# A change to a kernel

A Trainium2 kernel in Tile for eight cores. Each change is traced through the code before it is run; then its result is given, and at the end why.

## The inputs

From the reference program:

~~~python
D_MODEL = 1024
BATCH = 1
SEQ = 1024
DEPTH = 1
GRID_W = 64
N_HEADS_A = 8
HEAD_DIM = 64
W_ATTN = N_HEADS_A * HEAD_DIM
WIN_H = 8
WIN_W = 16
N_BLOCKS_B = 8
BLOCK_W = 64
W_LRU = N_BLOCKS_B * BLOCK_W
CONV_W = 4
C_LRU = 8.0
SPLITS = (W_ATTN, W_ATTN, W_ATTN, W_ATTN, W_LRU, W_LRU, D_MODEL, D_MODEL)
D_IN = sum(SPLITS)
ALPHA = (2 * DEPTH) ** 0.25
BETA = (8 * DEPTH) ** -0.25
LN_EPS = 1e-5
kernel_name = "hybrid_natten_rglru_deepnorm_encoder"
_drawn_inputs = setup_float32
def setup_float32(seed: int = 0) -> dict:
    key = jax.random.key(0)
    ks = jax.random.split(key, 16)
    f32 = jnp.float32
    D = D_MODEL
    x = jax.random.normal(ks[0], (BATCH, SEQ, D), f32)
    emb_ln_g = 1.0 + 0.01 * jax.random.normal(ks[1], (D,), f32)
    emb_ln_b = 0.01 * jax.random.normal(ks[2], (D,), f32)
    w_in = jax.random.normal(ks[3], (DEPTH, D, D_IN), f32) * D ** -0.5
    rpb = 0.1 * jax.random.normal(ks[4], (DEPTH, N_HEADS_A, 2 * WIN_H - 1, 2 * WIN_W - 1), f32)
    conv_w = jax.random.normal(ks[5], (DEPTH, CONV_W, W_LRU), f32) * CONV_W ** -0.5
    conv_b = 0.01 * jax.random.normal(ks[6], (DEPTH, W_LRU), f32)
    lru_gate_w = jax.random.normal(ks[7], (DEPTH, 2, 2, N_BLOCKS_B, BLOCK_W, BLOCK_W), f32) * BLOCK_W ** -0.5
    lru_gate_b = 0.01 * jax.random.normal(ks[8], (DEPTH, 2, 2, N_BLOCKS_B, BLOCK_W), f32)
    a_c = jax.random.uniform(ks[9], (DEPTH, 2, W_LRU), f32, 0.9, 0.999)
    a_base = a_c ** (1.0 / C_LRU)
    lru_lambda = jnp.log(a_base) - jnp.log1p(-a_base)
    w_branch_attn = jax.random.normal(ks[10], (DEPTH, W_ATTN, D), f32) * (W_ATTN ** -0.5) * BETA
    w_branch_lru = jax.random.normal(ks[11], (DEPTH, W_LRU, D), f32) * (W_LRU ** -0.5) * BETA
    b_merge = 0.01 * jax.random.normal(ks[12], (DEPTH, 2, D), f32)
    w_out = jax.random.normal(ks[13], (DEPTH, D, D), f32) * (D ** -0.5) * BETA
    ln_g = 1.0 + 0.01 * jax.random.normal(ks[14], (DEPTH, D), f32)
    ln_b = 0.01 * jax.random.normal(ks[15], (DEPTH, D), f32)
    return {"x": x, "emb_ln_g": emb_ln_g, "emb_ln_b": emb_ln_b, "w_in": w_in, "rpb": rpb,
            "conv_w": conv_w, "conv_b": conv_b, "lru_gate_w": lru_gate_w, "lru_gate_b": lru_gate_b,
            "lru_lambda": lru_lambda, "w_branch_attn": w_branch_attn, "w_branch_lru": w_branch_lru,
            "b_merge": b_merge, "w_out": w_out, "ln_g": ln_g, "ln_b": ln_b}
def setup_float32(seed=0):
    import zlib
    import numpy as np
    out = dict(_drawn_inputs(seed))
    spreads = {}
    factors = {'emb_ln_g': 5.257,
     'emb_ln_b': 4.091,
     'rpb': 8.0,
     'conv_b': 5.943,
     'lru_gate_b': 64.0,
     'w_branch_attn': 3.997,
     'b_merge': 35.963,
     'ln_g': 33.115,
     'ln_b': 32.956}
    for name, (base, spread) in spreads.items():
        noise = np.random.default_rng([zlib.crc32(name.encode()), seed]).standard_normal(out[name].shape)
        drawn = base * np.exp(spread * noise) if base else spread * noise
        out[name] = __import__('jax').numpy.asarray(drawn.astype(out[name].dtype))
    for name, factor in factors.items():
        out[name] = (out[name] * factor).astype(out[name].dtype)
    return out
def setup_inputs():
    return {k: jnp.asarray(v).astype(jnp.bfloat16) for k, v in setup_float32(0).items()}
~~~

## The kernel

This version passes the check below.

~~~python
import contextlib
import math
import ml_dtypes
import numpy as np
import concourse.bass as bass
import concourse.tile as tile
from concourse import mybir
from concourse.replica_groups import get_cc_xor_peer_info
F32 = mybir.dt.float32
BF = mybir.dt.bfloat16
ACT = mybir.ActivationFunctionType
OP = mybir.AluOpType
AX = mybir.AxisListType
ALPHA = 2.0 ** 0.25
EPS = 1e-5
BIG = -(2.0 ** 20)
S8 = ("core_a", "core_b", "hbm")
GROUPS = [list(range(8))]
def input_shard_spec():
    return {
        "rpb": (None, S8, None, None),
        "conv_w": (None, None, S8),
        "conv_b": (None, S8),
        "lru_gate_w": (None, None, None, S8, None, None),
        "lru_gate_b": (None, None, None, S8, None),
        "lru_lambda": (None, None, S8),
    }
def _mask_tables():
    rows, cols = 16, 64
    rs = np.clip(np.arange(rows) - 4, 0, 8)
    cs = np.clip(np.arange(cols) - 8, 0, 48)
    q = np.zeros((64, rows, cols), np.float32)
    k = np.zeros((64, rows, cols), np.float32)
    for a in range(9):
        q[a] = (rs == a)[:, None]
        kr = np.arange(rows)
        k[a] = np.where((kr >= a) & (kr < a + 8), 0.0, BIG)[:, None]
    for a in range(49):
        q[9 + a] = (cs == a)[None, :]
        kc = np.arange(cols)
        k[9 + a] = np.where((kc >= a) & (kc < a + 16), 0.0, BIG)[None, :]
    q = q.reshape(64, 2, 8, 4, 16)[:, :, ::-1, :, ::-1].transpose(0, 1, 3, 2, 4)
    return np.ascontiguousarray(q.reshape(64, 1024)).astype(ml_dtypes.bfloat16), k.reshape(64, 1024).astype(ml_dtypes.bfloat16)
def _route(arm, r, xor):
    p = get_cc_xor_peer_info(arm.logical, xor)
    return r ^ xor, p.peer_pid, p.peer_routing_id, p.peer_dma_mask
def _split_masks(routes):
    far = [i for i, t in enumerate(routes) if t[3] != 0xFFFF]
    near = [i for i, t in enumerate(routes) if t[3] == 0xFFFF]
    used = 0
    masks = [0] * len(routes)
    for i in far + near:
        n = 0
        for e in range(16):
            if n < 2 and (routes[i][3] >> e) & 1 and not (used >> e) & 1:
                masks[i] |= 1 << e
                used |= 1 << e
                n += 1
        assert n == 2
    return masks
def _ap(t, offset, dims):
    return bass.AP(t, offset, dims)
def kernel(tc, ins, outs):
    nc = tc.nc
    out = outs[0]
    x = ins["x"]
    w_in = ins["w_in"]
    ET = mybir.EngineType
    def hd(a):
        return a.tensor if isinstance(a, bass.AP) else a
    qm_np, km_np = _mask_tables()
    bf = ml_dtypes.bfloat16
    ident_d = nc.inline_tensor(np.eye(128).astype(bf), name="ident_c")
    qm_d = nc.inline_tensor(qm_np, name="qmask_c")
    km_d = nc.inline_tensor(km_np, name="kmask_c")
    sel = np.zeros((128, 2, 128), np.float32)
    sel[4:6, 0] = 1.0
    sel[64:128, 1, 0:64] = np.eye(64)
    sel_d = nc.inline_tensor(sel.reshape(128, 256).astype(bf), name="sel_c")
    pid = {}
    with contextlib.ExitStack() as es:
        cp = es.enter_context(tc.sbuf_pool(name="const", bufs=1))
        wk = es.enter_context(tc.sbuf_pool(name="work", bufs=2))
        wk4 = es.enter_context(tc.sbuf_pool(name="work4", bufs=4))
        pm = es.enter_context(tc.psum_pool(name="pmm", bufs=4))
        pt = es.enter_context(tc.psum_pool(name="ptr", bufs=3))
        pv = es.enter_context(tc.psum_pool(name="ppv", bufs=1))
        dp = es.enter_context(tc.tile_pool(name="dram", bufs=1, space=bass.MemoryType.DRAM))
        es.enter_context(tc.manual_schedule(engines={ET.PE, ET.Activation, ET.SP, ET.DVE}))
        def T(name, shape, dt=BF):
            return cp.tile(shape, dt, name=name)
        xall = T("xall", [128, 8, 1024])
        wr = T("wr", [128, 3, 8, 128])
        BASES = [2560, 2048, 512, 1024, 0, 1536]
        ident2 = T("ident2", [128, 128])
        ident = ident2[:, :]
        vecs = T("vecs", [32, 128])
        selt = T("selt", [128, 2, 128])
        def xload(t0, n):
            nc.sync.dma_start(xall[:, t0:t0 + n, :], x[0, t0 * 128:(t0 + n) * 128, :].rearrange("(i p) f -> p i f", p=128))
        def wslice(j):
            nc.sync.dma_start(wr[:, j // 2, :, 64 * (j % 2):64 * (j % 2) + 64], w_in[0].rearrange("(k p) c -> p k c", p=128)[:, :, bass.ds(pid["sp"] * 64 + BASES[j], 64)])
        xo = T("xo", [128, 1024])
        PAD = 160
        rpad = dp.tile([1, PAD * 2 + 465], BF, name="rpad")
        rph = ins["rpb"][0, 0].rearrange("a b -> (a b)").unsqueeze(0)
        rt = rpad[:, :]
        nc.sync.dma_start(ident2[:], ident_d[:, :])
        xload(0, 2)
        nc.sync.dma_start(vecs[0:8, :], ins["emb_ln_g"][:].rearrange("(k p) -> k p", p=128))
        nc.sync.dma_start(vecs[8:16, :], ins["emb_ln_b"][:].rearrange("(k p) -> k p", p=128))
        nc.sync.dma_start(vecs[16:32, :], ins["b_merge"][0].rearrange("t (k p) -> (t k) p", p=128))
        xload(2, 2)
        pid["sp"] = nc.sync.partition_id()
        for j in range(2):
            wslice(j)
        nc.sync.dma_start(xo[:], x[0, bass.ds(pid["sp"] * 128, 128), :])
        for j in range(2, 4):
            wslice(j)
        nc.sync.dma_start(selt[:], sel_d[:, :].rearrange("p (a b) -> p a b", a=2))
        for t in (4, 6):
            xload(t, 2)
        for j in range(4, 6):
            wslice(j)
        nc.sync.dma_start(rpad[:, PAD:PAD + 465], rph)
        nc.sync.dma_start(_ap(rt.tensor, rt.offset + 0, [[PAD + 465, 2], [1, PAD]]), _ap(rph.tensor, rph.offset, [[0, 2], [1, PAD]]))
        nc.scalar.preload_act_table_set("natural_log_exp_and_others")
        warm = T("warm", [128, 512])
        nc.vector.memset(warm[:], 0.0)
        epsc = T("epsc", [128, 4], F32)
        for c, val in enumerate((EPS, EPS / (ALPHA * ALPHA), 1e-30, math.log(0.5))):
            nc.vector.memset(epsc[:, c:c + 1], val)
        u2 = T("u2", [128, 1027])
        nc.gpsimd.memset(u2[:, 0:2], 0.0)
        nc.gpsimd.memset(u2[:, 1024:1027], 0.0)
        gw = T("gw", [128, 2, 128])
        nc.gpsimd.memset(gw[:], 0.0)
        bz = T("bz", [128, 8, 2])
        cw = T("cw", [128, 4])
        for d in range(2):
            nc.gpsimd.dma_start(cw[64 * d:64 * d + 64], _ap(hd(ins["conv_w"]), 0, [[1, 64], [64, 4]]), allow_slow_non_contiguous=True)
        lam = T("lam", [128, 1])
        nc.gpsimd.dma_start(lam[:], ins["lru_lambda"][0].rearrange("a c -> (a c)").unsqueeze(1))
        cb = T("cb", [128, 1])
        nc.gpsimd.dma_start(cb[:], _ap(hd(ins["conv_b"]), 0, [[0, 2], [1, 64], [1, 1]]), allow_slow_non_contiguous=True)
        gb = T("gb", [128, 2])
        qT = T("qT", [128, 1024])
        kT = T("kT", [128, 1024])
        def warmup(n):
            ps = pm.tile([128, 512], F32, name="mm")
            for _ in range(n):
                nc.tensor.matmul(ps[:], warm[:, 0:128], warm[:], start=True, stop=True)
        warmup(10)
        vT = T("vT", [128, 32], F32)
        vB = T("vB", [128, 16])
        hb = T("hb", [128, 16], F32)
        def vec_prep():
            vps = pm.tile([128, 32], BF, name="mm")
            nc.tensor.transpose(vps[:], vecs[:], ident[0:32, 0:32])
            nc.vector.tensor_copy(vB[:], vps[:, 0:16])
            nc.vector.tensor_copy(bz[:], vps[:, 0:16].rearrange("p (a k) -> p k a", a=2))
            nc.vector.tensor_copy(vT[:], vps[:])
            nc.vector.tensor_scalar(hb[:], vps[:, 16:32], 0.5, None, OP.mult)
        wrow = T("wrow", [128, 3, 128])
        wcol = T("wcol", [128, 3, 128])
        nc.gpsimd.memset(wcol[:], 0.0)
        def sums(cs):
            c0, n = cs[0], len(cs)
            ps = pm.tile([128, n, 2], F32, name="mm")
            for c in cs:
                for k in range(8):
                    nc.tensor.matmul(ps[:, c - c0, :], wr[:, c, k, :], bz[:, k, :], start=(k == 0), stop=(k == 7))
            cs_ = slice(c0, c0 + n)
            nc.vector.tensor_scalar(wcol[:, cs_, 0:2], ps[:, :, 0:1].broadcast_to([128, n, 2]), -1.0, None, OP.mult)
            nc.vector.scalar_tensor_tensor(wcol[:, cs_, 2:3], ps[:, :, 0:1], -1.0, wcol[:, cs_, 0:1], OP.mult, OP.subtract)
            nc.vector.tensor_copy(wcol[:, cs_, 3:4], ps[:, :, 1:2])
        def sums_t(cs):
            c0, n = cs[0], len(cs)
            pst = pm.tile([128, n, 128], BF, name="mm")
            for c in cs:
                nc.tensor.transpose(pst[:, c - c0, :], wcol[:, c, :], ident)
            nc.vector.tensor_copy(wrow[:, c0:c0 + n, :], pst[:])
        xT = T("xT", [128, 8, 1024])
        mvs = T("mvs", [128, 2], F32)
        rstd = T("rstd", [128, 1], F32)
        cols = T("cols", [128, 128])
        rowo = T("rowo", [32, 128])
        rows6 = T("rows6", [128, 1024])
        nc.gpsimd.memset(cols[:], 0.0)
        nc.gpsimd.memset(rows6[32:64, :], 0.0)
        nc.gpsimd.memset(rows6[64:128, :], 0.0)
        rsb = T("rsb", [128, 1024], F32)
        def stats_a():
            st = wk.tile([128, 2, 6], F32, name="st")
            for c in range(2):
                nc.vector.bn_stats(st[:, c, :], xo[:, c * 512:(c + 1) * 512])
            nc.vector.bn_aggr(mvs[:], st[:].rearrange("p a b -> p (a b)"))
            lv = wk.tile([128, 1], F32, name="lv")
            nc.scalar.activation(lv[:], mvs[:, 1:2], ACT.Ln, bias=epsc[:, 0:1])
            nc.scalar.activation(rstd[:], lv[:], ACT.Exp, scale=-0.5)
            nc.scalar.activation(cols[:, 3:4], lv[:], ACT.Exp, scale=0.5)
            nc.vector.tensor_copy(cols[:, 0:3:2], mvs[:, 0:1].broadcast_to([128, 2]))
            nc.vector.tensor_tensor(cols[:, 1:2], mvs[:, 0:1], cols[:, 0:1], OP.subtract)
        def stats_b():
            nc.vector.tensor_copy(cols[:, 4:5], rstd[:])
            nc.vector.tensor_tensor(cols[:, 5:6], rstd[:], cols[:, 4:5], OP.subtract)
            nc.vector.scalar_tensor_tensor(mvs[:, 1:2], mvs[:, 0:1], -1.0, rstd[:], OP.mult, OP.mult)
        def stats_send():
            ps = pm.tile([128, 128], BF, name="mm")
            nc.tensor.transpose(ps[:], cols[:], ident)
            nc.vector.tensor_copy(rowo[:], ps[0:32, :])
            with tc.collective(replica_groups=GROUPS, shared_outs=[rows6[0:32, :]], sems=1) as cc:
                (recv,) = cc.sems
                for arm in tc.SwitchCoreId([ET.Pool], n=128):
                    r = arm.logical % 8
                    routes = [_route(arm, r, xr) for xr in range(8)]
                    masks = _split_masks(routes)
                    cc.remote_dma_fused([
                        bass.RemoteDMATransfer(dma_engine_mask=m, src=rowo[:],
                                               dst=bass.Dst(rows6[0:32, r * 128:(r + 1) * 128], rid=rid, pnc=pnc, write_sem=recv.sem))
                        for (dst, pnc, rid, _), m in zip(routes, masks)])
                cc.wait_inc(recv, 16, acquire=[rows6[0:32, :]])
        ho = T("ho", [128, 8, 128])
        xn = T("xn", [128, 1024])
        def own_norm():
            nc.vector.tensor_scalar(xn[:], xo[:], rstd[:], mvs[:, 1:2], OP.mult, OP.add)
        def own_tr():
            tp = pm.tile([128, 8, 128], BF, name="mm")
            for k in range(8):
                nc.tensor.transpose(tp[:, k, :], xn[:, k * 128:(k + 1) * 128], ident)
            return tp
        def own_ev(tp, ks):
            for k in ks:
                nc.scalar.activation(ho[:, k, :], tp[:, k, :], ACT.Identity, scale=vT[:, k:k + 1], bias=vT[:, 8 + k:9 + k])
        def row_bc(hf):
            pb = pm.tile([128, 512], F32, name="mm")
            nc.tensor.matmul(pb[:], selt[:, 0, :], rows6[:, HS[hf]], start=True, stop=True)
            nc.scalar.activation(rsb[:, HS[hf]], pb[:], ACT.Copy)
        HS = [slice(0, 512), slice(512, 1024)]
        def tr_tiles():
            return [pt.tile([128, 2, 512], BF, name="tr") for _ in range(3)] + [pv.tile([128, 2, 512], BF, name="pv")]
        def tr_mm(trs, hf, kk, pr):
            for k2 in range(2):
                k = 2 * kk + k2
                for i in (2 * pr, 2 * pr + 1):
                    nc.tensor.transpose(trs[kk][:, k2, i * 128:(i + 1) * 128], xall[:, 4 * hf + i, k * 128:(k + 1) * 128], ident)
        def tr_ev(trs, hf, k, act):
            tr = trs[k // 2]
            if act:
                nc.scalar.activation(xT[:, k, HS[hf]], tr[:, k % 2, :], ACT.Copy, scale=vT[:, k:k + 1])
            else:
                nc.vector.tensor_scalar(xT[:, k, HS[hf]], tr[:, k % 2, :], vT[:, k:k + 1], None, OP.mult)
        def proj(hf, c, ps=None, ks=range(8)):
            if ps is None:
                ps = pm.tile([128, 512], F32, name="mm")
            for k in ks:
                nc.tensor.matmul(ps[:], wr[:, c, k, :], xT[:, k, HS[hf]], start=(k == 0), stop=False)
            return ps
        def proj_end(ps, hf, c):
            nc.tensor.matmul(ps[:], wrow[:, c, :], rows6[:, HS[hf]], start=False, stop=True)
        K0 = [0, 8, 24, 32]
        zb = T("zb", [64, 1024])
        szb = T("szb", [64, 1024])
        za = T("za", [128, 1024])
        sza = T("sza", [128, 1024])
        vN = T("vN", [128, 1024])
        vTt = T("vTt", [128, 4, 16, 32])
        def ev_u2(ps, hf):
            sl = HS[hf]
            nc.vector.tensor_tensor(u2[0:64, 2 + hf * 512:2 + hf * 512 + 512], ps[64:128, :], rsb[64:128, sl], OP.mult)
            nc.scalar.activation(u2[64:128, 1 + hf * 512:1 + hf * 512 + 512], u2[0:64, 2 + hf * 512:2 + hf * 512 + 512], ACT.Copy)
        def ev_zb(ps, hf):
            sl = HS[hf]
            nc.vector.tensor_tensor(zb[:, sl], ps[0:64, :], rsb[0:64, sl], OP.mult)
            nc.scalar.activation(szb[:, sl], zb[:, sl], ACT.Tanh, scale=0.5)
            nc.gpsimd.tensor_tensor(szb[:, sl], szb[:, sl], zb[:, sl], OP.mult)
            nc.gpsimd.tensor_tensor(szb[:, sl], szb[:, sl], zb[:, sl], OP.add)
        def ev_k(ps, hf):
            sl = HS[hf]
            nc.vector.scalar_tensor_tensor(kT[0:64, sl], ps[0:64, :], 0.125, rsb[0:64, sl], OP.mult, OP.mult)
        def ev_v(ps, hf):
            sl = HS[hf]
            nc.vector.tensor_tensor(vN[64:128, sl], ps[64:128, :], rsb[64:128, sl], OP.mult)
            vn3 = vN[:, :].rearrange("p (r c) -> p r c", c=64)
            for g in range(4):
                nc.gpsimd.tensor_copy(vTt[64:128, g, 8 * hf:8 * hf + 8, :], vn3[64:128, 8 * hf:8 * hf + 8, K0[g]:K0[g] + 32])
        def ev_q(ps, hf):
            sl = HS[hf]
            src = ps[0:64, :].rearrange("p (r g c) -> p r g c", g=4, c=16)[:, ::-1, :, ::-1]
            rsv = rsb[0:64, sl].rearrange("p (r g c) -> p r g c", g=4, c=16)[:, ::-1, :, ::-1]
            dst = qT[0:64, sl].rearrange("p (g r c) -> p r g c", g=4, c=16)
            nc.vector.tensor_tensor(dst, src, rsv, OP.mult)
        def ev_za(ps, hf):
            sl = HS[hf]
            nc.vector.tensor_tensor(za[64:128, sl], ps[64:128, :], rsb[64:128, sl], OP.mult)
        def silu_a(hf):
            sl = HS[hf]
            nc.scalar.activation(sza[64:128, sl], za[64:128, sl], ACT.Tanh, scale=0.5)
            nc.gpsimd.tensor_tensor(sza[64:128, sl], sza[64:128, sl], za[64:128, sl], OP.mult)
            nc.gpsimd.tensor_tensor(sza[64:128, sl], sza[64:128, sl], za[64:128, sl], OP.add)
        lsm = T("lsm", [128, 6], F32)
        gbh = T("gbh", [128, 2], F32)
        cbf = T("cbf", [128, 1], F32)
        dg = T("dg", [128, 2, 2, 64])
        def lru_consts_act():
            nc.scalar.activation(lsm[:, 0:1], lam[:], ACT.Abs)
            nc.scalar.activation(lsm[:, 1:2], lsm[:, 0:1], ACT.Exp, scale=-1.0)
            nc.scalar.activation(lsm[:, 2:3], lsm[:, 1:2], ACT.Ln, bias=1.0)
        def lru_consts():
            nc.vector.tensor_scalar(lsm[:, 3:4], lam[:], -1.0, 0.0, OP.mult, OP.max)
            nc.vector.tensor_tensor(lsm[:, 3:4], lsm[:, 3:4], lsm[:, 2:3], OP.add)
            nc.vector.tensor_scalar(lsm[:, 4:5], lsm[:, 3:4], -4.0, None, OP.mult)
            nc.vector.tensor_scalar(lsm[:, 5:6], lsm[:, 3:4], 4.0, None, OP.mult)
            nc.vector.tensor_scalar(gbh[:], gb[:], 0.5, None, OP.mult)
            nc.vector.tensor_copy(cbf[:], cb[:])
            for d in range(2):
                bc = [64, 2, 2, 64]
                nc.gpsimd.tensor_tensor(dg[64 * d:64 * d + 64], ident[64 * d:64 * d + 64, 64 * d:64 * d + 64].unsqueeze(1).unsqueeze(1).broadcast_to(bc),
                                        cw[64 * d:64 * d + 64, d:4:2].unsqueeze(2).unsqueeze(3).broadcast_to(bc), OP.mult)
        uc = T("uc", [128, 1024])
        tr_ = T("th_r", [128, 1024], F32)
        ti = T("th_i", [128, 1024], F32)
        la = T("la", [128, 1024], F32)
        lq = T("lq", [128, 1024], F32)
        lm = T("lm", [128, 1024], F32)
        hh = T("hh", [128, 1024])
        hl = T("hl", [128, 1], F32)
        def lru_conv(hf):
            ps = pt.tile([128, 512], F32, name="tr")
            for j in range(2):
                nc.tensor.matmul(ps[:], dg[:, j, :, :].rearrange("p a b -> p (a b)"), u2[:, hf * 512 + 2 * j:hf * 512 + 2 * j + 512], start=(j == 0), stop=(j == 1))
            if hf == 0:
                nc.vector.tensor_scalar(uc[0:64, HS[hf]], ps[0:64, :], cbf[0:64, :], None, OP.add)
                nc.vector.tensor_scalar(uc[64:128, HS[1 - hf]], ps[64:128, ::-1], cbf[64:128, :], None, OP.add)
            else:
                nc.scalar.activation(uc[0:64, HS[hf]], ps[0:64, :], ACT.Identity, bias=cbf[0:64, :])
                nc.scalar.activation(uc[64:128, HS[1 - hf]], ps[64:128, ::-1], ACT.Identity, bias=cbf[64:128, :])
        def lru_gate(c, g, dst):
            ps = pt.tile([128, 512], F32, name="tr")
            nc.tensor.matmul(ps[:], gw[:, g, :], uc[:, HS[c]], start=True, stop=True)
            nc.scalar.activation(dst[:, HS[c]], ps[:], ACT.Tanh, scale=0.5, bias=gbh[:, g:g + 1])
        def lru_b(c):
            sl = HS[c]
            nc.scalar.activation(la[:, sl], tr_[:, sl], ACT.Exp, scale=lsm[:, 4:5], bias=lsm[:, 4:5])
            nc.scalar.activation(lq[:, sl], tr_[:, sl], ACT.Tanh, scale=lsm[:, 5:6], bias=lsm[:, 5:6])
            nc.gpsimd.tensor_tensor(lm[:, sl], la[:, sl], la[:, sl], OP.mult)
        def lru_i(c):
            sl = HS[c]
            nc.vector.scalar_tensor_tensor(ti[:, sl], ti[:, sl], 1.0, uc[:, sl], OP.add, OP.mult)
        def lru_m(c):
            sl = HS[c]
            nc.vector.scalar_tensor_tensor(lm[:, sl], lm[:, sl], 1.0, lq[:, sl], OP.add, OP.mult)
        def lru_sq(c):
            sl = HS[c]
            nc.scalar.activation(lm[:, sl], lm[:, sl], ACT.Ln, bias=epsc[:, 2:3])
            nc.scalar.activation(lm[:, sl], lm[:, sl], ACT.Exp, scale=0.5, bias=epsc[:, 3:4])
        def lru_x(c):
            sl = HS[c]
            if c == 0:
                nc.gpsimd.memset(lm[:, 0:1], 0.5)
            nc.gpsimd.tensor_tensor(ti[:, sl], ti[:, sl], lm[:, sl], OP.mult)
        def lru_scan(c):
            sl = HS[c]
            init = 0.0 if c == 0 else hl[:, 0:1]
            nc.vector.tensor_tensor_scan(hh[:, sl], la[:, sl], ti[:, sl], init, OP.mult, OP.add)
            if c == 0:
                nc.vector.tensor_copy(hl[:], hh[:, 511:512])
        yt = T("yt", [128, 1024])
        def lru_y(hf):
            sl = HS[hf]
            ps = pm.tile([128, 512], F32, name="mm")
            nc.tensor.matmul(ps[:], ident, hh[:, sl], start=True, stop=False)
            nc.tensor.matmul(ps[:], selt[:, 1, :], hh[:, HS[1 - hf]][:, ::-1], start=False, stop=True)
            nc.vector.scalar_tensor_tensor(yt[0:64, sl], ps[0:64, :], 0.25 / ALPHA, szb[:, sl], OP.mult, OP.mult)
        KIND = [0, 1, 1, 2]
        bias = T("bias", [128, 6, 384])
        ub = dp.tile([3, 16, 23 * 32], BF, name="ub")
        def late_small_loads():
            q = nc.gpsimd
            for d in range(2):
                q.dma_start(gb[64 * d:64 * d + 64], _ap(hd(ins["lru_gate_b"]), 128 * d, [[1, 64], [64, 2]]), allow_slow_non_contiguous=True)
            for d in range(2):
                q.dma_start(gw[64 * d:64 * d + 64, :, 64 * d:64 * d + 64],
                            ins["lru_gate_w"][0, d, :, 0].rearrange("g d e -> d g e"))
        wg = T("wg", [128, 8, 2048])
        wb = T("wb", [128, 4, 1024])
        wa = T("wa", [128, 4, 1024])
        wo = T("wo", [128, 8, 1024])
        lngb = T("lngb", [128, 2, 1024])
        def bulk_loads():
            q = nc.sync
            q.dma_start(qT[64:128, :], qm_d[:, :])
            q.dma_start(kT[64:128, :], km_d[:, :])
            ut = ub[:, :, :]
            for s in range(3):
                q.dma_start(ub[s].rearrange("p (r j) -> p r j", j=32),
                            _ap(rt.tensor, rt.offset + PAD - 4 * 31 - 8 * s, [[1, 16], [31, 23], [1, 32]]))
            def wgl(c):
                q.dma_start(wg[:, :, c * 512:(c + 1) * 512],
                            w_in[0].rearrange("(k p) c -> p k c", p=128)[:, :, 3072 + c * 512:3072 + (c + 1) * 512])
            wgl(0)
            for R in range(2):
                for s in range(3):
                    q.dma_start(bias[:, R * 3 + s, :],
                                _ap(ut.tensor, ut.offset + s * 16 * 736 + (4 - 4 * R) * 32, [[32, 8], [736, 16], [1, 384]]))
            for c in range(1, 4):
                wgl(c)
            q.dma_start(wb[:], ins["w_branch_lru"][0].rearrange("(j p) n -> p j n", p=128))
            q.dma_start(wa[:], ins["w_branch_attn"][0].rearrange("(j p) n -> p j n", p=128))
            q.dma_start(wo[:], ins["w_out"][0].rearrange("(k p) n -> p k n", p=128))
            q.dma_start(lngb[:, 0, :], _ap(hd(ins["ln_g"]), 0, [[0, 128], [1, 1024]]))
            q.dma_start(lngb[:, 1, :], _ap(hd(ins["ln_b"]), 0, [[0, 128], [1, 1024]]))
        va = T("va", [128, 4, 4, 128])
        nc.gpsimd.memset(va[:, :, :, 0:64], 0.0)
        k3 = kT[:, :].rearrange("p (r c) -> p r c", c=64)
        z3 = sza[:, :].rearrange("p (r c) -> p r c", c=64)
        y3 = yt[:, :].rearrange("p (r c) -> p r c", c=64)
        def v_tr():
            vps2 = pt.tile([128, 4, 4, 64], BF, name="tr")
            for rc in range(4):
                for g in range(4):
                    nc.tensor.transpose(vps2[:, rc, g, :], vTt[64:128, g, 4 * rc:4 * rc + 4, :].rearrange("p r c -> p (r c)"), ident[64:128, 64:128])
            nc.vector.tensor_copy(va[:, :, :, 64:128], vps2[:])
        def att_s(R, g):
            ps = pm.tile([128, 384], F32, name="mm")
            qs = slice(R * 512 + g * 128, R * 512 + g * 128 + 128)
            nc.tensor.matmul(ps[:], qT[:, qs], k3[:, 4 * R:4 * R + 12, K0[g]:K0[g] + 32], start=True, stop=False)
            nc.tensor.matmul(ps[:], ident, bias[:, R * 3 + KIND[g], :], start=False, stop=True)
            mx = wk4.tile([128, 1], F32, name="mx")
            nc.vector.tensor_reduce(mx[:], ps[:], AX.X, OP.max, negate=True)
            p = wk4.tile([128, 384], BF, name="p")
            sm = wk4.tile([128, 1], F32, name="sm")
            nc.scalar.activation(p[:], ps[:], ACT.Exp, bias=mx[:], accum_out=sm[:])
            return p, sm
        def att_n(pair):
            p, sm = pair
            rv = wk4.tile([128, 1], F32, name="rv")
            nc.vector.reciprocal(rv[:], sm[:])
            nc.vector.tensor_scalar(p[:], p[:], rv[:], None, OP.mult)
            return p
        def att_t(R, g, p, act=False):
            tp = pt.tile([128, 3, 128], BF, name="tr")
            for c in range(3):
                nc.tensor.transpose(tp[:, c, :], p[:, c * 128:(c + 1) * 128], ident)
            pT = wk4.tile([128, 3, 128], BF, name="pT")
            if act:
                nc.scalar.activation(pT[:], tp[:], ACT.Copy)
            else:
                nc.vector.tensor_copy(pT[:], tp[:])
            return pT
        def att_v(R, g, pT, po):
            for c in range(3):
                nc.tensor.matmul(po[:, g, :], va[:, R + c, g, :], pT[:, c, :], start=(c == 0), stop=(c == 2))
        def att_out(R, po):
            for g in range(4):
                nc.vector.scalar_tensor_tensor(y3[64:128, 8 * R:8 * R + 8, 16 * g:16 * g + 16],
                                               po[64:128, g, ::-1].rearrange("p (r c) -> p r c", c=16), 0.25 / ALPHA,
                                               z3[64:128, 8 * R:8 * R + 8, 16 * g:16 * g + 16], OP.mult, OP.mult)
        sg = T("sg", [128, 16, 128])
        gps = {}
        def gate_mm(mc):
            if mc % 4 == 0:
                gps[mc // 4] = pt.tile([128, 4, 128], F32, name="tr") if mc // 4 == 2 else pm.tile([128, 4, 128], F32, name="mm")
            ps = gps[mc // 4]
            for k in range(8):
                nc.tensor.matmul(ps[:, mc % 4, :], wg[:, k, mc * 128:(mc + 1) * 128], ho[:, k, :], start=(k == 0), stop=(k == 7))
        def gate_act(b4):
            for m in range(4):
                mc = b4 * 4 + m
                nc.scalar.activation(sg[:, mc, :], gps[b4][:, m, :], ACT.Tanh, scale=0.5, bias=hb[:, mc:mc + 1])
        ybr = T("ybr", [128, 4, 128])
        yar = T("yar", [128, 4, 128])
        def send(cc, src, p0, dst_t, ranks, sem):
            for arm in tc.SwitchCoreId([ET.Pool], n=128):
                r = arm.logical % 8
                routes = [_route(arm, r, xr) for xr in range(8)]
                masks = _split_masks(routes)
                cc.remote_dma_fused([
                    bass.RemoteDMATransfer(dma_engine_mask=m, src=src[p0:p0 + 64, d * 128:(d + 1) * 128],
                                           dst=bass.Dst(dst_t[64 * (r % 2):64 * (r % 2) + 64, r // 2, :], rid=rid, pnc=pnc, write_sem=sem.sem))
                    for (d, pnc, rid, _), m in zip(routes, masks) if d in ranks])
        bps = {}
        def branch_b(hb2):
            pb = pm.tile([128, 4, 128], F32, name="mm")
            for m in range(4):
                mc = hb2 * 4 + m
                for j in range(4):
                    nc.tensor.matmul(pb[:, m, :], wb[:, j, mc * 128:(mc + 1) * 128], ybr[:, j, :], start=(j == 0), stop=(j == 3))
            bps[hb2] = pb
        def branch_m(hb2):
            t2 = cp.tile([128, 4, 128], F32, name=f"t2_{hb2}")
            nc.vector.scalar_tensor_tensor(t2[:], sg[:, 8 + hb2 * 4:12 + hb2 * 4, :], 1.0, bps[hb2][:], OP.add, OP.mult)
            bps[hb2] = t2
        mT = T("mT", [128, 8, 128])
        def branch_a(hb2):
            pa = pm.tile([128, 4, 128], F32, name="mm")
            for m in range(4):
                mc = hb2 * 4 + m
                for j in range(4):
                    nc.tensor.matmul(pa[:, m, :], wa[:, j, mc * 128:(mc + 1) * 128], yar[:, j, :], start=(j == 0), stop=(j == 3))
            t1 = wk.tile([128, 4, 128], F32, name="t1")
            nc.vector.scalar_tensor_tensor(t1[:], sg[:, hb2 * 4:hb2 * 4 + 4, :], 1.0, pa[:], OP.add, OP.mult)
            nc.vector.tensor_tensor(mT[:, hb2 * 4:hb2 * 4 + 4, :], t1[:], bps[hb2][:], OP.add)
        trs = tr_tiles()
        for kk in range(4):
            tr_mm(trs, 0, kk, 0)
        vec_prep()
        warmup(3)
        late_small_loads()
        bulk_loads()
        for kk in range(4):
            tr_mm(trs, 0, kk, 1)
        for k in (0, 1, 4, 5, 7):
            tr_ev(trs, 0, k, False)
        for k in (2, 3, 6):
            tr_ev(trs, 0, k, True)
        stats_a()
        pz0 = proj(0, 0)
        stats_b()
        sums([0])
        stats_send()
        own_norm()
        lru_consts_act()
        nc.scalar.preload_act_table_set("exp_and_others")
        pk0 = proj(0, 1, None, range(4))
        op_ = own_tr()
        own_ev(op_, range(8))
        proj(0, 1, pk0, range(4, 8))
        sums([1])
        lru_consts()
        trs = tr_tiles()
        for pr in range(2):
            for kk in range(4):
                tr_mm(trs, 1, kk, pr)
        for k in (0, 1):
            tr_ev(trs, 1, k, False)
        for k in (2, 3, 6):
            tr_ev(trs, 1, k, True)
        sums_t([0, 1])
        for k in (4, 5, 7):
            tr_ev(trs, 1, k, False)
        row_bc(0)
        proj_end(pz0, 0, 0)
        proj_end(pk0, 0, 1)
        row_bc(1)
        pz1 = proj(1, 0)
        ev_u2(pz0, 0)
        proj_end(pz1, 1, 0)
        sums([2])
        ev_u2(pz1, 1)
        ev_zb(pz0, 0)
        pq0 = proj(0, 2, None, range(4))
        sums_t([2])
        proj(0, 2, pq0, range(4, 8))
        proj_end(pq0, 0, 2)
        ev_zb(pz1, 1)
        ev_k(pk0, 0)
        lru_conv(0)
        lru_conv(1)
        ev_v(pk0, 0)
        pk1 = proj(1, 1)
        proj_end(pk1, 1, 1)
        ev_q(pq0, 0)
        ev_za(pq0, 0)
        ev_k(pk1, 1)
        tiles = [(R, g) for R in range(2) for g in range(4)]
        ps_, pts, pns = {}, {}, {}
        lru_gate(0, 0, tr_)
        lru_gate(0, 1, ti)
        ps_[0] = att_s(*tiles[0])
        ev_v(pk1, 1)
        lru_i(0)
        pq1 = proj(1, 2, None, range(4))
        pns[0] = att_n(ps_[0])
        ps_[1] = att_s(*tiles[1])
        lru_gate(1, 0, tr_)
        lru_gate(1, 1, ti)
        proj(1, 2, pq1, range(4, 8))
        proj_end(pq1, 1, 2)
        lru_b(0)
        v_tr()
        pos_ = [pv.tile([128, 4, 128], F32, name="pv"), None]
        with tc.collective(replica_groups=GROUPS, shared_outs=[ybr[:], yar[:]], sems=2) as cc:
            sb_, sa_ = cc.sems
            for i in range(8):
                pts[i] = att_t(*tiles[i], pns[i])
                if i + 2 < 8:
                    ps_[i + 2] = att_s(*tiles[i + 2])
                if i + 1 < 8:
                    pns[i + 1] = att_n(ps_[i + 1])
                if i > 0:
                    att_v(*tiles[i - 1], pts[i - 1], pos_[tiles[i - 1][0]])
                if i == 0:
                    ev_q(pq1, 1)
                    lru_b(1)
                elif i == 1:
                    lru_i(1)
                    ev_za(pq1, 1)
                    silu_a(0)
                    silu_a(1)
                    nc.scalar.preload_act_table_set("natural_log_exp_and_others")
                elif i == 2:
                    lru_m(0)
                    lru_sq(0)
                    lru_m(1)
                elif i == 3:
                    lru_sq(1)
                    lru_x(0)
                elif i == 4:
                    nc.scalar.preload_act_table_set("exp_and_others")
                    lru_x(1)
                    att_out(0, pos_[0])
                    send(cc, yt, 64, yar, range(0, 4), sa_)
                    pos_[1] = pv.tile([128, 4, 128], F32, name="pv")
                elif i == 5:
                    lru_scan(0)
                    gate_act(0)
                elif i == 6:
                    lru_scan(1)
                    gate_act(1)
                elif i == 7:
                    gate_act(2)
                    lru_y(0)
                    lru_y(1)
                    send(cc, yt, 0, ybr, range(8), sb_)
                    cc.wait_inc(sb_, 16, acquire=[ybr[:]])
                for mc in range(2 * i, 2 * i + 2):
                    if mc < 12:
                        gate_mm(mc)
            att_v(*tiles[7], pts[7], pos_[1])
            att_out(1, pos_[1])
            send(cc, yt, 64, yar, range(4, 8), sa_)
            cc.wait_inc(sa_, 16, acquire=[yar[:]])
            for mc in range(12, 16):
                gate_mm(mc)
            gate_act(3)
            branch_b(0)
            branch_b(1)
            branch_m(0)
            branch_m(1)
        nc.scalar.preload_act_table_set("natural_log_exp_and_others")
        branch_a(0)
        branch_a(1)
        fin = T("fin", [128, 1024])
        st2 = T("st2", [128, 3, 6], F32)
        parts = [(0, 512), (512, 768), (768, 1024)]
        pos = [pm.tile([128, c1 - c0], F32, name="mm") for c0, c1 in parts]
        for pi, (c0, c1) in enumerate(parts):
            for kc in range(c0 // 128, c1 // 128):
                nc.tensor.matmul(pos[pi][:, kc * 128 - c0:kc * 128 - c0 + 128], ho[:, kc, :], ident, start=(kc * 128 == c0), stop=False, skip_group_check=True)
        for kh in range(2):
            for pi, (c0, c1) in enumerate(parts):
                for k in range(4 * kh, 4 * kh + 4):
                    nc.tensor.matmul(pos[pi][:], mT[:, k, :], wo[:, k, c0:c1], start=False, stop=(k == 7), skip_group_check=True)
        for pi in range(3):
            nc.vector.bn_stats(st2[:, pi, :], pos[pi][:])
        mv2 = T("mv2", [128, 2], F32)
        nc.vector.bn_aggr(mv2[:], st2[:].rearrange("p a b -> p (a b)"))
        rs2 = T("rs2", [128, 1], F32)
        nmr = T("nmr", [128, 1], F32)
        tn = T("tn", [128, 512], F32)
        t1b = T("t1b", [128, 512])
        nc.scalar.activation(rs2[:], mv2[:, 1:2], ACT.Ln, bias=epsc[:, 1:2])
        nc.scalar.activation(rs2[:], rs2[:], ACT.Exp, scale=-0.5)
        for n in range(2):
            sl = slice(256 * n, 256 * n + 256)
            nc.vector.scalar_tensor_tensor(tn[:, sl], pos[0][:, sl], mv2[:, 0:1], lngb[:, 0, sl], OP.subtract, OP.mult)
            if n == 0:
                nc.vector.scalar_tensor_tensor(nmr[:], mv2[:, 0:1], -1.0, rs2[:], OP.mult, OP.mult)
            nc.vector.scalar_tensor_tensor(fin[:, sl], tn[:, sl], rs2[:], lngb[:, 1, sl], OP.mult, OP.add)
        for pi in (1, 2):
            nc.scalar.activation(t1b[:, 256 * (pi - 1):256 * pi], pos[pi][:], ACT.Identity, scale=rs2[:], bias=nmr[:])
        nc.vector.tensor_tensor(t1b[:], t1b[:], lngb[:, 0, HS[1]], OP.mult)
        nc.vector.tensor_tensor(fin[:, HS[1]], t1b[:], lngb[:, 1, HS[1]], OP.add)
        ga = xall
        FS = [slice(0, 256), slice(256, 512), slice(512, 1024)]
        with tc.collective(replica_groups=GROUPS, shared_outs=[ga[:]], sems=6) as cc:
            for arm in tc.SwitchCoreId([mybir.EngineType.Pool], n=128):
                r = arm.logical % 8
                if r == 0:
                    cc.wait_entry_barrier(synchronizes=[ga[:]])
                    for n in range(3):
                        cc.wait_inc(cc.sems[2 * n], 3 * 16, acquire=[ga[:, 1:4, FS[n]]])
                        cc.wait_inc(cc.sems[2 * n + 1], 4 * 8, acquire=[ga[:, 4:8, FS[n]]])
                else:
                    _, pnc, rid, mask = _route(arm, r, r)
                    for n in range(3):
                        cc.remote_dma(ga[:, r, FS[n]], fin[:, FS[n]], remote_sem=cc.sems[2 * n + (r >= 4)], pid=pnc, routing_id=rid, dma_engine_mask=mask)
        o3 = out[0].rearrange("(r p) f -> p r f", p=128)
        for arm in tc.SwitchCoreId([mybir.EngineType.SP], n=128):
            if arm.logical % 8 == 0:
                for n in range(3):
                    nc.sync.dma_start(o3[:, 0, FS[n]], fin[:, FS[n]])
                    nc.sync.dma_start(o3[:, 1:4, FS[n]], ga[:, 1:4, FS[n]])
                    nc.sync.dma_start(o3[:, 4:8, FS[n]], ga[:, 4:8, FS[n]])
~~~

## The check

Each version is built for the chip and then run in the instruction-level simulator with its race detector on. The run must end, and the outputs must be finite and agree with the reference within bounds. A version can fail by a data race, a semaphore race, a deadlock, NaN or inf, wrong values, a read of memory that it has not written, or a refusal by the build. The simulator fills memory that was never written with NaN and refuses most reads of bytes that still belong to an earlier tile. Tile gives a tile its slot at its first write; tiles of one tag take their slots in the order in which the code first writes them, while other ready work may be reordered; a deadlock over slots is found when the kernel is built.

## Change 1, to the kernel above

~~~diff
--- before.py
+++ after.py
@@ -280,7 +280,7 @@
             nc.vector.scalar_tensor_tensor(kT[0:64, sl], ps[0:64, :], 0.125, rsb[0:64, sl], OP.mult, OP.mult)
         def ev_v(ps, hf):
             sl = HS[hf]
-            nc.vector.tensor_tensor(vN[64:128, sl], ps[64:128, :], rsb[64:128, sl], OP.mult)
+            nc.vector.scalar_tensor_tensor(vN[64:128, sl], ps[64:128, :], 0.25 / ALPHA, rsb[64:128, sl], OP.mult, OP.mult)
             vn3 = vN[:, :].rearrange("p (r c) -> p r c", c=64)
             for g in range(4):
                 nc.gpsimd.tensor_copy(vTt[64:128, g, 8 * hf:8 * hf + 8, :], vn3[64:128, 8 * hf:8 * hf + 8, K0[g]:K0[g] + 32])
@@ -329,12 +329,8 @@
             ps = pt.tile([128, 512], F32, name="tr")
             for j in range(2):
                 nc.tensor.matmul(ps[:], dg[:, j, :, :].rearrange("p a b -> p (a b)"), u2[:, hf * 512 + 2 * j:hf * 512 + 2 * j + 512], start=(j == 0), stop=(j == 1))
-            if hf == 0:
-                nc.vector.tensor_scalar(uc[0:64, HS[hf]], ps[0:64, :], cbf[0:64, :], None, OP.add)
-                nc.vector.tensor_scalar(uc[64:128, HS[1 - hf]], ps[64:128, ::-1], cbf[64:128, :], None, OP.add)
-            else:
-                nc.scalar.activation(uc[0:64, HS[hf]], ps[0:64, :], ACT.Identity, bias=cbf[0:64, :])
-                nc.scalar.activation(uc[64:128, HS[1 - hf]], ps[64:128, ::-1], ACT.Identity, bias=cbf[64:128, :])
+            nc.scalar.activation(uc[0:64, HS[hf]], ps[0:64, :], ACT.Identity, bias=cbf[0:64, :])
+            nc.scalar.activation(uc[64:128, HS[1 - hf]], ps[64:128, ::-1], ACT.Identity, bias=cbf[64:128, :])
         def lru_gate(c, g, dst):
             ps = pt.tile([128, 512], F32, name="tr")
             nc.tensor.matmul(ps[:], gw[:, g, :], uc[:, HS[c]], start=True, stop=True)
@@ -452,15 +448,14 @@
             for c in range(3):
                 nc.tensor.matmul(po[:, g, :], va[:, R + c, g, :], pT[:, c, :], start=(c == 0), stop=(c == 2))
         def att_out(R, po):
-            for g in range(4):
-                nc.vector.scalar_tensor_tensor(y3[64:128, 8 * R:8 * R + 8, 16 * g:16 * g + 16],
-                                               po[64:128, g, ::-1].rearrange("p (r c) -> p r c", c=16), 0.25 / ALPHA,
-                                               z3[64:128, 8 * R:8 * R + 8, 16 * g:16 * g + 16], OP.mult, OP.mult)
+            nc.vector.tensor_tensor(y3[64:128, 8 * R:8 * R + 8, :].rearrange("p r (g c) -> p g r c", c=16),
+                                    po[64:128, :, ::-1].rearrange("p g (r c) -> p g r c", c=16),
+                                    z3[64:128, 8 * R:8 * R + 8, :].rearrange("p r (g c) -> p g r c", c=16), OP.mult)
         sg = T("sg", [128, 16, 128])
         gps = {}
         def gate_mm(mc):
             if mc % 4 == 0:
-                gps[mc // 4] = pt.tile([128, 4, 128], F32, name="tr") if mc // 4 == 2 else pm.tile([128, 4, 128], F32, name="mm")
+                gps[mc // 4] = pm.tile([128, 4, 128], F32, name="mm")
             ps = gps[mc // 4]
             for k in range(8):
                 nc.tensor.matmul(ps[:, mc % 4, :], wg[:, k, mc * 128:(mc + 1) * 128], ho[:, k, :], start=(k == 0), stop=(k == 7))
@@ -510,58 +505,57 @@
         bulk_loads()
         for kk in range(4):
             tr_mm(trs, 0, kk, 1)
-        for k in (0, 1, 4, 5, 7):
+        for k in (0, 1, 4, 5):
             tr_ev(trs, 0, k, False)
-        for k in (2, 3, 6):
+        for k in (2, 3, 6, 7):
             tr_ev(trs, 0, k, True)
         stats_a()
         pz0 = proj(0, 0)
         stats_b()
-        sums([0])
+        pk0 = proj(0, 1, None, range(6))
         stats_send()
+        proj(0, 1, pk0, range(6, 8))
         own_norm()
         lru_consts_act()
         nc.scalar.preload_act_table_set("exp_and_others")
-        pk0 = proj(0, 1, None, range(4))
+        sums([0, 1])
         op_ = own_tr()
         own_ev(op_, range(8))
-        proj(0, 1, pk0, range(4, 8))
-        sums([1])
         lru_consts()
         trs = tr_tiles()
         for pr in range(2):
             for kk in range(4):
                 tr_mm(trs, 1, kk, pr)
-        for k in (0, 1):
-            tr_ev(trs, 1, k, False)
-        for k in (2, 3, 6):
+        sums_t([0, 1])
+        for k in (2, 3):
             tr_ev(trs, 1, k, True)
-        sums_t([0, 1])
-        for k in (4, 5, 7):
+        for k in (0, 1, 4, 5):
             tr_ev(trs, 1, k, False)
         row_bc(0)
+        for k in (6, 7):
+            tr_ev(trs, 1, k, False)
         proj_end(pz0, 0, 0)
         proj_end(pk0, 0, 1)
         row_bc(1)
+        ev_u2(pz0, 0)
+        ev_zb(pz0, 0)
         pz1 = proj(1, 0)
-        ev_u2(pz0, 0)
         proj_end(pz1, 1, 0)
+        ev_k(pk0, 0)
         sums([2])
         ev_u2(pz1, 1)
-        ev_zb(pz0, 0)
+        ev_zb(pz1, 1)
         pq0 = proj(0, 2, None, range(4))
         sums_t([2])
         proj(0, 2, pq0, range(4, 8))
         proj_end(pq0, 0, 2)
-        ev_zb(pz1, 1)
-        ev_k(pk0, 0)
+        ev_v(pk0, 0)
         lru_conv(0)
         lru_conv(1)
-        ev_v(pk0, 0)
+        ev_q(pq0, 0)
+        ev_za(pq0, 0)
         pk1 = proj(1, 1)
         proj_end(pk1, 1, 1)
-        ev_q(pq0, 0)
-        ev_za(pq0, 0)
         ev_k(pk1, 1)
         tiles = [(R, g) for R in range(2) for g in range(4)]
         ps_, pts, pns = {}, {}, {}
@@ -569,14 +563,14 @@
         lru_gate(0, 1, ti)
         ps_[0] = att_s(*tiles[0])
         ev_v(pk1, 1)
-        lru_i(0)
         pq1 = proj(1, 2, None, range(4))
+        ps_[1] = att_s(*tiles[1])
         pns[0] = att_n(ps_[0])
-        ps_[1] = att_s(*tiles[1])
         lru_gate(1, 0, tr_)
         lru_gate(1, 1, ti)
         proj(1, 2, pq1, range(4, 8))
         proj_end(pq1, 1, 2)
+        lru_i(0)
         lru_b(0)
         v_tr()
         pos_ = [pv.tile([128, 4, 128], F32, name="pv"), None]
@@ -592,48 +586,45 @@
                     att_v(*tiles[i - 1], pts[i - 1], pos_[tiles[i - 1][0]])
                 if i == 0:
                     ev_q(pq1, 1)
+                    ev_za(pq1, 1)
                     lru_b(1)
                 elif i == 1:
-                    lru_i(1)
-                    ev_za(pq1, 1)
                     silu_a(0)
                     silu_a(1)
                     nc.scalar.preload_act_table_set("natural_log_exp_and_others")
+                    lru_i(1)
                 elif i == 2:
                     lru_m(0)
                     lru_sq(0)
+                elif i == 3:
                     lru_m(1)
-                elif i == 3:
                     lru_sq(1)
                     lru_x(0)
                 elif i == 4:
-                    nc.scalar.preload_act_table_set("exp_and_others")
                     lru_x(1)
                     att_out(0, pos_[0])
                     send(cc, yt, 64, yar, range(0, 4), sa_)
                     pos_[1] = pv.tile([128, 4, 128], F32, name="pv")
                 elif i == 5:
+                    nc.scalar.preload_act_table_set("exp_and_others")
                     lru_scan(0)
-                    gate_act(0)
                 elif i == 6:
                     lru_scan(1)
-                    gate_act(1)
-                elif i == 7:
-                    gate_act(2)
-                    lru_y(0)
-                    lru_y(1)
-                    send(cc, yt, 0, ybr, range(8), sb_)
-                    cc.wait_inc(sb_, 16, acquire=[ybr[:]])
-                for mc in range(2 * i, 2 * i + 2):
-                    if mc < 12:
-                        gate_mm(mc)
+                    gate_act(0)
+                gate_mm(i)
+            gate_act(1)
             att_v(*tiles[7], pts[7], pos_[1])
+            lru_y(0)
+            lru_y(1)
+            send(cc, yt, 0, ybr, range(8), sb_)
             att_out(1, pos_[1])
             send(cc, yt, 64, yar, range(4, 8), sa_)
+            for mc in range(8, 16):
+                gate_mm(mc)
+            gate_act(2)
+            gate_act(3)
+            cc.wait_inc(sb_, 16, acquire=[ybr[:]])
             cc.wait_inc(sa_, 16, acquire=[yar[:]])
-            for mc in range(12, 16):
-                gate_mm(mc)
-            gate_act(3)
             branch_b(0)
             branch_b(1)
             branch_m(0)
~~~

### Trace

1. Hunks in order.
 - `ev_v`: `tensor_tensor` becomes `scalar_tensor_tensor` with 0.25 / ALPHA into `vN[64:128]`.
 - `lru_conv`: both halves of `uc` are now evacuated by ScalarE.
 - `att_out`: four scaled instructions become one `tensor_tensor` over `[64,4,8,16]`, with no constant.
 - `gate_mm`: `gps[2]` moves from tag "tr" (3 slots) to "mm" (4 slots).
 - Prologue: `sums([0])` and `sums([1])` become `sums([0, 1])`, `pk0` is split 6+2, and the `tr_ev`, `ev_*` and `sums_t` calls are reordered.
 - Attention start and loop: `ps_[1]`, `lru_i`, `lru_m`, `ev_za` and the table preloads move. The loop does one `gate_mm(i)` per trip.
 - Tail: `lru_y`, the send of `ybr`, the gates and both waits move after the loop.

2. Is the constant kept exactly once? `vN` feeds only `vTt`, then `va[:, :, :, 64:128]`, then `po[64:128]`. `att_out` drops the constant and `ev_v` supplies it for both halves. The output is linear in v, and the softmax weights do not see it. Only a bf16 rounding of v changes. The operands of `ev_v` are one PSUM and one SBUF tensor, both at partition 64, the same form as `ev_k`.

3. Does the new `att_out` address the same elements? For g, r, c the output is yt column 512R + 64r + 16g + c. `"p r (g c) -> p g r c"` on `y3[64:128, 8R:8R+8, :]` gives strides 16, 64, 1, which is that column. The source `po[64:128, :, ::-1]` split `(r c)` reads element 127-(16r+c) of group g, as the old `po[64:128, g, ::-1]` did. Each pattern has three free dims. One PSUM input is within the Trainium skill's PSUM page, which says a second PSUM input would read as zeros; z3 is in SBUF. The output is bf16 in SBUF. Addresses match.

4. Is all of `po` written before the single read? At i=4, `att_v(*tiles[3], ...)` precedes `att_out(0, pos_[0])`, so g=0..3 of R=0 are done. For R=1, `att_v(*tiles[7], pts[7], pos_[1])` stands after the loop and before `att_out(1, ...)`. `pos_[1]` first gets written by tile 4 at i=5, after the only slot of "pv" is read at i=4. The z input for R=0 comes from `silu_a(0)` at i=1.

5. "mm" slots, prologue. `pz0` and `pk0` stay live, leaving two slots. The `stats_send` tile is freed by the DVE copy to `rowo`, and the `sums([0, 1])` tile by its DVE readers. `own_tr` takes the first and `sums_t` the second. Could DVE be blocked here? Its order is stats, `rowo`, `own_norm`, `wcol`, `lru_consts`, `wrow`; each waits only on PE work emitted earlier. Then `row_bc(0)` and `row_bc(1)` are freed by ScalarE. `pz1` is the third long-lived tile, and `sums([2])` the fourth. `pq0` needs one more: `ev_u2(pz0, 0)` and `ev_zb(pz0, 0)` free `pz0` and are emitted earlier. `sums_t([2])` reuses the slot of `sums([2])` or `pz1`. No cycle appears.

6. Do `sums([0, 1])` groups in one bank harm each other? c=0 runs k=0..7 with its stop before c=1 starts. The start of c=1 clears bits, not data, so the closed c=0 columns remain. `wr` blocks 0 and 1 come from `wslice(0..3)`, and `wcol` was zeroed by Pool. The slices with n=2 are `[128,2,2]` and `[128,2,1]`, consistent in shape.

7. `tr_ev` for hf=1: ScalarE does k=2,3; DVE does 0,1,4,5 and then 6,7. All eight are covered once before `pz1 = proj(1, 0)`. For hf=0, DVE does 0,1,4,5 and ScalarE 2,3,6,7. `row_bc(0)` stands between the DVE groups, but it uses PE and ScalarE only, so k=6,7 do not depend on it. The second `tr_tiles` takes three "tr" and one "pv" slot, all freed by the hf=0 evacuations.

8. `lru_conv` on ScalarE: `cbf` is fp32 and written by `lru_consts` earlier. The reversed read `ps[64:128, ::-1]` was already taken by the hf=1 branch. `u2` is filled by `ev_u2(pz0, 0)` and `ev_u2(pz1, 1)`, both before the convs. `lru_gate(0, ...)` reads `uc[:, HS[0]]`, written by conv 0 (low partitions) and conv 1 (high), both emitted first.

9. Attention start: `att_s(1)` now precedes `att_n(ps_[0])`. Its live tiles are `pk1`, ps0, `pq1`, ps1, exactly four; `ev_v(pk1, 1)` is emitted before and frees `pk1`. Its k rows 0..11 need `ev_k(pk1, 1)`, emitted before. In `wk4`, two tiles per tag are live of four slots. `pq1` is finished after `att_s(1)` and read at i=0 by `ev_q` and `ev_za`. The first R=1 score is `att_s(4)` at i=2, after `ev_q(pq1, 1)`.

10. "mm" slots in the loop. i=0: `att_s(2)` with `pq1`, ps1 and possibly ps0, then `gate_mm(0)` takes a slot once the Exp of ps0 ends, which ScalarE holds earlier in its queue. i=4: `gate_mm(4)` takes `gps[1]`; `gps[0]` is held until `gate_act(0)` at i=6. Two slots serve `att_s(6)` and `att_s(7)`; each earlier score tile frees by a max and an Exp emitted before. After the loop `gate_act(1)` releases `gps[1]`. `lru_y` uses two, then gates 8..15 fill `gps[2]` and `gps[3]`, `gate_act(2)` and `gate_act(3)` follow, then two `branch_b` tiles. All sixteen mc run once, and every release is emitted before its waiter.

11. LRU chain: `lru_i(0)` follows `lru_gate(0, 1, ti)`. `lru_m(1)` at i=3 precedes `lru_sq(1)`. `lru_x(1)` at i=4 precedes `lru_scan(1)` at i=6, which uses `hl` from i=5. `lru_y` reads both halves of `hh` after the loop. Table sets: Tanh in `silu_a` comes before the ln set is loaded, `lru_sq` at i=2,3 is inside it, and the exp set returns at i=5 before `gate_act(0)` at i=6.

12. Sends and waits. The Pool order is yar 0..3, ybr, yar 4..7, then wait sb, wait sa. Could a reader pass a missing wait? `ybr` is first read in `branch_b`, after both waits, and `yar` in `branch_a`. Each receiver still gets eight writes per semaphore and waits for 16, and sb and sa are separate. Does a later write hit a source in flight? `att_out(1)` writes yt[64:128, 512:1024]; the open sends read yt[64:128, 0:512] and yt[0:64]. They are disjoint. Delaying the sb wait removes a block before the last send, so no core waits for a peer that waits for it.

13. Weighing: no fault was found. The riskiest new access is the single `att_out` read of the whole `po` with a permuted output; step 3's address match and the `att_v(*tiles[3], ...)` line close it. Next is the "mm" budget, closed by `gate_act(0)` at i=6 and `gate_act(1)`. The forecast is that the version passes.

Verdict before the run: it passes the check (chance of passing: 86 in 100).

### Result

The version passed the check.

## Why change 1 passed

A near version read memory that it had not written, or went out of bounds:

~~~text
concourse.bass_interp.WorkerFailure: Worker process crashed during simulation: 1 (exit code 1), 2 (exit code 1), 3 (exit code 1), 4 (exit code 1), 5 (exit code 1), 6 (exit code 1), 7 (exit code 1), 8 (exit code 1)
Worker 1 raised RuntimeError: Attempt to read data for psum tensor mm_1009 (id: 48) accessed memory that's potentially conflicting with
- mm_576 (line 236, id: 19)
(The other workers' errors are in this exception's `raised`, and on stderr.)
~~~

From that version to this one:

~~~diff
--- before.py
+++ after.py
@@ -612,7 +612,6 @@
                     lru_scan(1)
                     gate_act(0)
-                elif i == 7:
-                    gate_act(1)
                 gate_mm(i)
+            gate_act(1)
             att_v(*tiles[7], pts[7], pos_[1])
             lru_y(0)
~~~

The easiest place to break was the order of `gate_act(1)` and `gate_mm(7)`. `gate_act(1)` makes four ScalarE reads, `gps[b4][:, m, :]` for m = 0..3, covering mc 4..7. With one `gate_mm(i)` per trip, the last quarter, `ps[:, 3, :]`, is written only at i=7. In the passing version `gate_act(1)` stands after the loop, so that write is traced first and the read depends on it. `gate_act(0)` at i=6 is safe because mc 0..3 ended at i=3.

In the near version `elif i == 7:` ran `gate_act(1)` just ahead of `gate_mm(i)`. The fourth read then named bytes of the new "mm" tile that nothing had yet written through that tile. The message fits: a read of `mm_1009` met bytes "potentially conflicting with" the earlier `mm_576`. The message names no instruction, but only this move separates the versions, and `gps[1]` is the only PSUM tile that `gate_act(1)` reads.

The deciding rule comes from the check and the message: most reads of bytes that still belong to an earlier tile are refused, this one among them. Automatic dependencies cannot make a read follow a write that the code issues after it.

The rescaled output also holds: `0.25 / ALPHA` moved from `att_out` to `ev_v`, once for each half.

On a chip. No chip run of this version is shown, and a pass in the simulator leaves that open.

The trace in hindsight. The real hazard was only partly tested. Step 10 counted slots and that "All sixteen mc run once", but not that `gate_mm(7)` precedes the reads of `gate_act(1)`.

Step 1: "both waits move after the loop" is false. Only the `sb_` wait moved out; `cc.wait_inc(sa_, ...)` already stood there. The same step's "the gates" is too wide: mc 12..15 and `gate_act(3)` already stood after the loop, and `gate_act(0)` stays inside it. Its "the table preloads move" is false too: only the later `exp_and_others` preload moves, from i=4 to i=5.

Step 5: "each waits only on PE work emitted earlier" is false. `stats_b` and `own_norm` read `rstd`, and `lru_consts` reads `lsm[:, 2:3]`, all from ScalarE.

Step 12: "then wait sb, wait sa" in the Pool order, and "removes a block before the last send", are false. By default `cc.wait_inc` executes nothing and holds no engine; later uses of the acquired buffer wait.

The pass settles the "mm" slot doubts for the build.

To carry over. When the loop that fills a PSUM tile piece by piece is respaced, check that each reader of the whole tile is traced after the trip that writes its last piece: here `gate_act(1)` after `gate_mm(7)`.
